# A change to a kernel

A Trainium2 kernel in raw Bass. Each change is traced through the code before it is run; then its result is given, and at the end why.

## The inputs

From the reference program:

~~~python
D_MODEL = 1024
BATCH = 1
SEQ = 512
DEPTH = 2
GRID_W = 64
CTX_LEN = 256
ROPE_THETA = 10000.0
NORM_EPS = 1e-6
SUBLN_EPS = 1e-5
LN_EPS = 1e-5
Q_BLOCK = 128
A_GROUPS = 8
A_WIDTH = D_MODEL // 2
A_GROUP_DIM = A_WIDTH // A_GROUPS
A_CHUNK = 128
B_HEADS = 4
B_HEAD_DIM = 64
B_V_DIM = 2 * B_HEAD_DIM
B_WIDTH = B_HEADS * B_V_DIM
B_QK = B_HEADS * 2 * B_HEAD_DIM
EVEN_IN = 3 * A_WIDTH + 2 * B_QK + 2 * B_WIDTH
EVEN_MIX = A_WIDTH + B_WIDTH
EVEN_SPLITS = (A_WIDTH, 2 * A_WIDTH, 3 * A_WIDTH, 3 * A_WIDTH + B_QK,
               3 * A_WIDTH + 2 * B_QK, 3 * A_WIDTH + 2 * B_QK + B_WIDTH)
C_HEADS = 8
C_NOPE = 128
C_ROPE = 64
C_V = 128
C_Q_RANK = 256
C_KV_RANK = 128
C_WIDTH = C_HEADS * C_V
ODD_IN = C_Q_RANK + C_KV_RANK + C_ROPE + C_WIDTH
ODD_SPLITS = (C_Q_RANK, C_Q_RANK + C_KV_RANK, C_Q_RANK + C_KV_RANK + C_ROPE)
N_EVEN = (DEPTH + 1) // 2
N_ODD = DEPTH // 2
F32 = jnp.float32
DEPTH_2 = 1
HEAD_DIM = 64
ATTN_HEADS = 8
ATTN_KV_HEADS = 2
RET_HEADS = 4
def setup_inputs(seed=0):
    out = dict(first_inputs(seed))
    for name, value in second_inputs(seed + 1).items():
        if name != "x":
            out[name + "_2"] = value
    return out
def setup_inputs(seed=0):
    import zlib
    import numpy as np
    out = dict(_drawn_inputs(seed))
    spreads = {}
    factors = {'norm_w': 7.422,
     'ada_b': 4.306,
     'a_bs': 8.0,
     'a_ln_w': 8.0,
     'a_ln_b': 8.0,
     'b_lq1': 7.433,
     'b_lk1': 3.922,
     'b_lq2': 64.0,
     'b_lk2': 7.066,
     'b_subln_w': 8.0,
     'c_q_norm_w': 8.0,
     'c_wq_b': 2.695,
     'c_kv_norm_w': 8.0,
     'b_ada_2': 4.392,
     'norm1_g_2': 3.706,
     'attn_q_norm_2': 8.0,
     'attn_k_norm_2': 8.0,
     'ret_gn_g_2': 5.265,
     'ret_gn_b_2': 8.0,
     'norm2_g_2': 2.753,
     'moe_b_grp_2': 6.347,
     'moe_b_exp_2': 8.0}
    for name, (base, spread) in spreads.items():
        noise = np.random.default_rng([zlib.crc32(name.encode()), seed]).standard_normal(out[name].shape)
        drawn = base * np.exp(spread * noise) if base else spread * noise
        out[name] = jnp.asarray(drawn.astype(out[name].dtype))
    for name, factor in factors.items():
        out[name] = (out[name] * factor).astype(out[name].dtype)
    return out
~~~

## The kernel

This version passes the check below. Parts that the changes do not touch are left out, as marked.

~~~python
from contextlib import ExitStack
import numpy as np
import concourse.bass as bass
from concourse import mybir
ALU = mybir.AluOpType
ACT = mybir.ActivationFunctionType
F32 = mybir.dt.float32
F32R = mybir.dt.float32r
AX = mybir.AxisListType.X
P = 128
D = 1024
KT = D // P
CTX, SEQ = 256, 512
TOK = CTX + SEQ
CT, LT = CTX // P, SEQ // P
NT = CT + LT
EPS, SUBLN_EPS, LN_EPS = 1e-6, 1e-5, 1e-5
LAM_INIT = 0.8 - 0.6 * 1.0
PIECE = 2048
RAW, SPLIT = 3, 4
# ... lines 21 to 29 left out
KB = 1024
# ... lines 31 to 35 left out
VEC = {}
_at = 0
for _name, _n in (("norm0", 8), ("norm1", 8), ("norm2", 8), ("ada0", 24), ("ada1", 24), ("ada2", 48),
                  ("spatial_b", 8), ("q_norm", 2), ("kv_norm", 1), ("decay", 8)):
# ... lines 40 to 45 stand in the diff
    def job(self, *name):
# ... lines 47 to 49 left out
    def piece(self, name, source, kind):
        self.pieces.append(dict(name=name, source=source, kind=kind, last=None))
    def finish(self):
        self.number = {p["name"]: g for g, p in enumerate(self.pieces)}
        self.splits = [p for p in self.pieces if p["kind"] == "split"]
# ... lines 55 to 59 left out
        self.xt = {j: n for n, j in enumerate(writers)}
def make_plan(src):
    plan = Plan()
    late = []
    def ada(layer, chunks):
        for c in chunks:
            late.append((layer, c, plan.job("ada", layer, c)))
    def stream_late():
        for layer, c, job in late:
# ... lines 69 to 72 left out
    def chunk(layer, what, c, jobs):
        for h in range(2):
            plan.piece((layer, what, h), src[layer][c, h], "split")
        for j in jobs:
            job = plan.job(layer, what, j)
        for p in plan.pieces[-2:]:
            p["last"] = job
        stream_late()
    tiles = range(NT)
    for c in range(4):
        plan.job("ada", 0, c)
    for kt in range(KT):
        plan.job("norm", "even", kt)
    chunk("even", "av", 1, tiles)
    ada(0, [4])
    chunk("even", "au", 0, tiles)
    ada(0, [5])
    chunk("even", "az", 2, tiles)
    ada(1, [0])
    chunk("even", "bv", 5, tiles)
# ... lines 93 to 95 left out
    chunk("even", "bz", 6, tiles)
# ... lines 97 to 106 left out
    for kt in range(4):
# ... lines 108 to 117 left out
    for kt in range(4, 8):
        plan.job("mix", "b", kt)
    chunk("eout", "o", 0, tiles)
    ada(1, [4])
    chunk("eout", "p", 1, tiles)
    ada(1, [5])
    lat = range(CT, NT)
# ... lines 125 to 140 stand in the diff
            if what == "q":
# ... lines 142 to 144 left out
            if what == "kv":
                for m in tiles:
                    job = plan.job("v", g, m)
            plan.pieces[-1]["last"] = job
# ... lines 149 to 151 left out
        for j in range(2):
            plan.job("rope", "qr", 2 * g + j)
        for u in range(2):
            plan.job("S", "odd", 16 * g + u)
        for u in range(16):
            plan.job("T", "odd", 16 * g + u)
# ... lines 158 to 182 stand in the diff
    for kt in range(2):
# ... lines 184 to 201 left out
    for kt in range(KT):
# ... lines 203 to 208 left out
    for kt in range(KT):
# ... lines 210 to 216 left out
def build(nc, src, out):
    plan = make_plan(src)
    jobs, pieces, splits, number = plan.jobs, plan.pieces, plan.splits, plan.number
# ... lines 220 to 224 left out
    with ExitStack() as stack:
        def sb(name, shape, dt=F32):
            return stack.enter_context(nc.sbuf_tensor(name, shape, dt))
        def sem(name):
            return stack.enter_context(nc.semaphore(name))
        raw = sb("raw", [P, RAW, PIECE])
        split_base = (nc.sbuf_base + 31) // 32 * 32
        whi = sb("whi", [P, SPLIT, PIECE], F32R)
        wlo = sb("wlo", [P, SPLIT, PIECE], F32R)
# ... lines 234 to 237 left out
        def at(name, base, offset, shape, dt=F32):
            return nc.alloc_sbuf_tensor_at(name, shape, dt, offset=base + offset)
        early = at("early", split_base, 0, [P, 8, PIECE])
# ... lines 241 to 246 left out
        ao = at("ao", g_base, 0, [P, NT, 512])
# ... lines 248 to 252 left out
        h_rows = at("h_rows", g_base, 12 * KB, [P, NT, D])
# ... lines 254 to 269 left out
        qa = at("qa", g_base, 0, [P, LT, 512])
        kk = at("kk", g_base, 8 * KB, [P, NT, 512])
        vr = at("vr", g_base, 20 * KB, [P, NT, 512])
        gr = at("gr", g_base, 32 * KB, [P, LT, 512])
        qr = at("qr", g_base, 40 * KB, [P, LT, 256])
# ... lines 275 to 300 left out
        ident = sb("ident", [P, P])
        rope_perm = sb("rope_perm", [P, P])
        cos_t = sb("cos_t", [P, SEQ])
        sin_t = sb("sin_t", [P, SEQ])
        vecs = sb("vecs", [P, VECS])
        cvec = sb("cvec", [P, 2, KT, 2])
        mod = [sb("mod0", [P, 24, 2]), sb("mod1", [P, 24, 2]), sb("mod2", [P, 48, 2])]
# ... lines 308 to 314 stand in the diff
        spatial_w = at("spatial_w", gate_base, 0, [P, 8, P])
# ... lines 316 to 324 stand in the diff
        weh = [whi[:, i, :] for i in range(SPLIT)] + [
            at("weh4", g_base, 0, [P, PIECE], F32R)[:], at("weh5", g_base, 36 * KB, [P, PIECE], F32R)[:]]
        wel = [wlo[:, i, :] for i in range(SPLIT)] + [
# ... lines 328 to 332 left out
        before = rc[:, P:2 * P]
# ... lines 334 to 346 left out
        rstd = stat[:, 6:12]
# ... lines 348 to 359 left out
        s_raw = [sem(f"s_raw{i}") for i in range(RAW)]
        s_hi, s_lo = sem("s_hi"), sem("s_lo")
        s_mm = [sem(f"s_mm{i}") for i in range(SLOTS)]
        s_ev = [sem(f"s_ev{i}") for i in range(SLOTS)]
        s_act, s_dve, s_pool = sem("s_act"), sem("s_dve"), sem("s_pool")
# ... lines 365 to 370 stand in the diff
        s_mod, s_half = sem("s_mod"), sem("s_half")
# ... lines 372 to 397 left out
        s_ew = [sem(f"s_ew{i}") for i in range(RAW)]
# ... lines 399 to 411 left out
        def filled(eng, *job):
            n = jobs[job]
            eng.wait_ge(s_mm[n % SLOTS], n // SLOTS + 1)
            return slot(job)
# ... lines 416 to 418 left out
        def ev(*job):
            return s_ev[jobs[job] % SLOTS], jobs[job] // SLOTS + 1
        def landed(eng, g):
            eng.wait_ge(s_raw[g % RAW], 16 * (g // RAW + 1))
        class Own:
            def __init__(self, eng, s):
                self.eng, self.s, self.count = eng, s, {}
            def free(self, ins, s=None):
                s = s or self.s
                if isinstance(s, tuple):
                    self.last = s
                else:
                    n = self.count[s.name] = self.count.get(s.name, 0) + 1
                    self.last = s, n
                ins.then_inc(self.last[0], 1)
# ... lines 434 to 442 left out
        def _(sp):
            sp.dma_start(cvec[:], src["cvec"]).then_inc(s_c, 16)
            sp.dma_start(vecs[:], src["vecs"]).then_inc(s_const, 16)
            sp.dma_start(ident[:], src["ident"]).then_inc(s_const, 16)
            for c in range(4):
                for h in range(2):
                    sp.dma_start(early[:, 2 * c + h, :], src["ada0"][c, h]).then_inc(s_early[c], 16)
            for g, p in enumerate(pieces):
                if g >= RAW:
                    old = pieces[g - RAW]
                    if old["kind"] == "split":
                        sp.wait_ge(s_hi, old["k"] + 1)
                        sp.wait_ge(s_lo, old["k"] + 1)
# ... lines 456 to 458 left out
                sp.dma_start(raw[:, g % RAW, 0:width], p["source"]).then_inc(s_raw[g % RAW], 16)
            sp.wait_ge(s_blocks, 1)
            blocks = sp.value_load(blocks_i[0:1, 41:42], min_val=8, max_val=BLOCKS)
            with sp.Fori(0, blocks) as j:
                e = sp.value_load(blocks_i[0:1, bass.ds(j, 1)], min_val=0, max_val=EXPERTS - 1)
                for i in range(PARTS):
                    sp.wait_ge(s_el, PARTS * j + i + 1)
                    sp.dma_start(raw[:, i % RAW, :], src["experts"][bass.ds(e, 1), i].rearrange("a p n -> (a p) n"))\
                        .then_inc(s_ew[i % RAW], 16)
            for m in range(LT):
                sp.wait_ge(s_fin, m + 1)
                sp.dma_start(out[P * m:P * m + P, :], h_rows[:, CT + m, :]).then_inc(s_out, 16)
            sp.wait_ge(s_out, 16 * LT)
        @block.gpsimd
        def _(pool):
# ... lines 474 to 488 stand in the diff
            powers(mv.rearrange("p (m c) -> p m c", c=2)[:, :, 1], mv.rearrange("p (m c) -> p m c", c=2)[:, :, 1],
# ... lines 490 to 503 left out
            for m in range(NT):
                pool.dma_start(h_rows[:, m, :], src["x"][m]).then_inc(s_xr, 16)
# ... lines 506 to 510 left out
            for m in range(LT):
                pool.dma_start(h_dram[m], h_rows[:, CT + m, :]).then_inc(s_spill, 16)
# ... lines 513 to 533 left out
            for m in range(LT):
                pool.dma_start(h_rows[:, CT + m, :], h_dram[m]).then_inc(s_hr, 16)
            for m in range(CT):
                pool.dma_start(h_rows[:, m, :], src["ctx2"][m]).then_inc(s_ctx2, 16)
            row_powers(2 * NT + 2 * LT, s_rs2)
            pool.wait_ge(s_first, LT)
            for m in range(LT):
                pool.dma_start(x2_dram[m], h_rows[:, CT + m, :]).then_inc(s_x2st, 16)
            pool.dma_start(gn[:], src["gn"]).then_inc(s_gnl, 16)
            for dst, name in ((cos_t, "cos_r"), (sin_t, "sin_r"), (subln, "qk_norm")):
                pool.dma_start(dst[:, 0:src[name].shape[-1]], src[name]).then_inc(s_rt, 16)
# ... lines 545 to 556 left out
            for m in range(LT):
                pool.dma_start(h_rows[:, CT + m, :], x2_dram[m]).then_inc(s_h3r, 16)
            pool.dma_start(rc[:], src["route_c"]).then_inc(s_rcl, 16)
            pool.dma_start(sin_t[:, 0:324], src["router"]).then_inc(s_rcl, 16)
            pool.dma_start(vecs[:, VEC["norm2"]], src["norm2_g"]).then_inc(s_rcl, 16)
# ... lines 562 to 566 left out
            with pool.Fori(blocks, BLOCKS + 1) as j:
                pool.dma_start(pair_dram[bass.ds(j * P, P), :], h_rows[:, CT, :]).then_inc(s_fill, 16)
            pool.dma_start(x2_dram[0], h_rows[:, CT, :]).then_inc(s_yst, 16)
# ... lines 570 to 586 left out
        def _(act):
            own = Own(act, s_act)
            made = [0]
            def split_high(upto):
                upto = upto if isinstance(upto, int) else plan.through[upto]
                while made[0] < min(upto, len(splits)):
# ... lines 593 to 595 left out
                    if k >= SPLIT:
                        filled(act, *splits[k - SPLIT]["last"])
                    own(nc.scalar.activation(whi[:, k % SPLIT, 0:w], raw[:, number[splits[k]["name"]] % RAW, 0:w],
                                         ACT.Copy), s_hi)
                    made[0] += 1
            act.wait_ge(s_c, 16)
            own(nc.scalar.activation(cvec[:], cvec[:], ACT.Silu), s_cvec)
            for m in list(range(CT, NT)) + list(range(CT)):
                act.wait_ge(s_x[m], 16)
# ... lines 605 to 610 stand in the diff
                evacuated(act, "norm", "even", kt)
                own(nc.scalar.activation(xth[:, kt, :], tmp[:, kt % 2, :], ACT.Copy), s_xhi)
            split_high(4)
            def chunk(c, layer, what, func, dst, after=None):
                split_high(2 * (c + 2))
                for m in range(NT):
                    v = filled(act, layer, what, m)
                    own(nc.scalar.activation(dst(m), v[:, 0:512], func), ev(layer, what, m))
# ... lines 619 to 676 left out
            def squares(tiles, ready, count):
# ... lines 678 to 684 stand in the diff
                    evacuated(act, "norm", stage, kt)
# ... lines 686 to 710 left out
            def exps(stage, u, pbuf, nb, scale):
# ... lines 712 to 715 left out
                own(nc.scalar.activation(pbuf[:, u % 3, :], slot(("S", stage, u))[:, 0:TOK], ACT.Exp, bias=st[:, 1:2],
                                         scale=scale, accum_out=st[:, 2:3]), ev("S", stage, u))
# ... lines 718 to 732 left out
                exps("odd", 16 * g, po, s_nbo, O_SCALE)
                exps("odd", 16 * g + 1, po, s_nbo, O_SCALE)
# ... lines 735 to 740 left out
                        exps("odd", u + 2, po, s_nbo, O_SCALE)
# ... lines 742 to 810 left out
            def high(j, i):
                act.wait_ge(s_ew[i % RAW], 32 * j + 16 * (i // RAW + 1))
                act.wait_ge(s_used, PARTS * j + i + 1)
                nc.scalar.activation(weh[i], raw[:, i % RAW, :], ACT.Copy).then_inc(s_eh, 1)
# ... lines 815 to 842 left out
            nc.scalar.activation(route[:, 29:30], half[:, 0:1], ACT.Copy).then_inc(s_hth, 1)
            nc.scalar.activation(route[:, 30:31], half[:, 0:1], ACT.Copy).then_inc(s_yev, 1)
# ... lines 845 to 850 left out
            block_of(last, False)
# ... lines 852 to 858 stand in the diff
            own = Own(dve, s_dve)
            made = [0]
            def split_low(upto):
                upto = upto if isinstance(upto, int) else plan.through[upto]
                while made[0] < min(upto, len(splits)):
# ... lines 864 to 877 stand in the diff
            def modulate(stage, layer, kt):
                v = filled(dve, "norm", stage, kt)
                sh = mod[layer][:, kt, :]
                own(nc.vector.tensor_scalar(tmp[:, kt % 2, CTX:TOK], v[:, 0:SEQ], scale_t[:, kt, 0:1], sh[:, 0:1],
                                            ALU.mult, ALU.add))
                own(nc.vector.tensor_scalar(tmp[:, kt % 2, 0:CTX], v[:, SEQ:TOK], scale_t[:, kt, 1:2], sh[:, 1:2],
                                        ALU.mult, ALU.add), ev("norm", stage, kt))
            def norm(stage, layer):
# ... lines 886 to 889 left out
                for kt in range(KT):
                    if kt + 1 < KT:
                        modulate(stage, layer, kt + 1)
                    evacuated(dve, "norm", stage, kt)
                    own(xt_low(("norm", stage, kt), kt, tmp[:, kt % 2, :]), s_xlo)
            dve.wait_ge(s_const, 32)
            dve.wait_ge(s_const2, 16 * 8)
            pr = tmp[:, 0, 0:128].rearrange("p (a b) -> p a b", a=2)
# ... lines 898 to 908 stand in the diff
            norm("even", 0)
            split_low(4)
            for m in range(NT):
                evacuated(dve, "even", "av", m)
# ... lines 913 to 943 left out
            for i, (what, dst, ready) in enumerate((("q", qt, s_q), ("k", kt_, s_k))):
# ... lines 945 to 949 left out
                for f in range(4):
                    v = filled(dve, "rope", what, f)
                    lat = dst[:, f, CTX:TOK]
# ... lines 953 to 1018 left out
            def normalise(tiles, ready, count, stored, total):
                dve.wait_ge(ready, count)
# ... lines 1021 to 1025 left out
            norm("odd", 1)
            split_low(("odd", "z"))
            for m in range(NT):
                evacuated(dve, "odd", "a", m)
                t = tmp[:, 0, 0:384]
                own(nc.vector.tensor_tensor(t, a_rows[:, m, 0:384], a_rows[:, m, 0:384], ALU.mult))
# ... lines 1032 to 1038 stand in the diff
                    own(nc.vector.tensor_scalar(a_rows[:, m, 0:256], a_rows[:, m, 0:256], osum[:, 12 + m:13 + m], None,
                                                ALU.mult))
# ... lines 1041 to 1043 left out
            qn, kvn = vecs[:, VEC["q_norm"]], vecs[:, VEC["kv_norm"]]
# ... lines 1045 to 1051 left out
            for kt in range(2):
                dve.wait_ge(s_ct_hi, kt + 1)
                own(nc.vector.tensor_tensor(cql[:, kt, :], cq_f[:, kt, :],
                                            cqh[:, kt, :].bitcast(F32), ALU.subtract), s_ct_lo)
            dve.wait_ge(s_ct_hi, 3)
            own(nc.vector.tensor_tensor(ckvl[:], ckv_f[:], ckvh[:].bitcast(F32), ALU.subtract), s_ct_lo)
            def rotate(job, lat, t, ready):
                v = filled(dve, *job)
                own(nc.vector.tensor_tensor(t, v[:, 0:SEQ], sin_t[:], ALU.mult), ev(*job))
# ... lines 1061 to 1067 stand in the diff
                own(nc.vector.tensor_reduce(st[:, 0:1], v[:, 0:TOK], AX, ALU.max))
                own(nc.vector.tensor_scalar(st[:, 1:2], st[:, 0:1], -scale, None, ALU.mult), nb)
            def scaled_out(stage, u, dst, n):
# ... lines 1071 to 1073 left out
                v = filled(dve, "O", stage, u)
# ... lines 1075 to 1081 stand in the diff
                    rotate(("rope", "qr", 2 * g + j), q_r[:, j, :], tmp[:, 0, 0:SEQ], s_qr)
                split_low(("kv", 1) if g == 0 else ("oout", "o"))
                maximum("odd", 16 * g, s_nbo, O_SCALE)
                maximum("odd", 16 * g + 1, s_nbo, O_SCALE)
                for u in range(16 * g, 16 * g + 16):
# ... lines 1087 to 1089 left out
                    scaled_out("odd", u, oo_rows[:, m, P * h:P * h + P], P)
# ... lines 1091 to 1097 stand in the diff
                    dve.wait_ge(s_xhi, plan.xt[("mix", stage, kt)] + 1)
                    own(nc.vector.tensor_tensor(xtl[:, kt, CTX:TOK], v[:, 0:SEQ], xth[:, kt, CTX:TOK].bitcast(F32),
                                                ALU.subtract), ev("mix", stage, kt))
            def add_out(stage, loaded, ready, nexts):
                dve.wait_ge(loaded, 16 * LT)
                for c, what in enumerate("op"):
                    split_low(nexts[c])
                    for m in range(CT, NT):
                        v = filled(dve, stage, what, m)
                        own(nc.vector.tensor_tensor(tmp[:, m % 2, 0:512], v[:, 0:512],
                                                    gate_rows[:, 0, 512 * c:512 * c + 512], ALU.mult), ev(stage, what, m))
# ... lines 1109 to 1115 stand in the diff
            dve.wait_ge(s_rs2, 2)
            dve.wait_ge(s_fw, 16)
            for m in range(CT, NT):
                own(nc.vector.tensor_scalar(h_rows[:, m, :], h_rows[:, m, :], rstd[:, m:m + 1], None, ALU.mult))
                own(nc.vector.tensor_tensor(h_rows[:, m, :], h_rows[:, m, :], final_w[:], ALU.mult), s_first)
            normalise(range(NT), s_rs2, 3, s_x2st, 16 * LT)
            norm("second", 2)
# ... lines 1123 to 1138 left out
            def head_norm(x, heads, powers, which):
                x = x.rearrange("p (h d) -> p h d", d=64)
                own(nc.vector.tensor_tensor(x, x, powers.unsqueeze(2).broadcast_to([P, heads, 64]), ALU.mult))
                own(nc.vector.tensor_tensor(x, x, subln[:, 64 * which:64 * which + 64].unsqueeze(1)
                                            .broadcast_to([P, heads, 64]), ALU.mult))
            split_low(("second", "kk"))
# ... lines 1145 to 1174 stand in the diff
            dve.wait_ge(s_lge, 1)
# ... lines 1176 to 1306 left out
            first = top_start = tmp[:, 1, 0:33]
# ... lines 1308 to 1342 left out
            def one_hot(j):
                for m in range(LT):
                    ins = nc.vector.tensor_scalar(hot[:, m, :], col, where[:, bass.ds(j * LT + m, 1)], None, ALU.is_equal)
                ins.then_inc(s_hot, 1)
            def low(j, i):
                dve.wait_ge(s_eh, PARTS * j + i + 1)
                nc.vector.tensor_tensor(wel[i], raw[:, i % RAW, :], weh[i].bitcast(F32), ALU.subtract).then_inc(s_el, 1)
            def turned(j):
                for h in range(2):
                    dve.wait_ge(s_xeh, 2 * j + h + 1)
                    at_h = slice(4 * h, 4 * h + 4)
                    nc.vector.tensor_tensor(xel[:, at_h, :], ps[:, 2 + h, :].rearrange("p (k n) -> p k n", k=4),
                                            xeh[:, at_h, :].bitcast(F32), ALU.subtract).then_inc(s_xel, 1)
            def block_of(j, nxt):
# ... lines 1357 to 1366 left out
                nc.vector.tensor_tensor(htl[:], ps[:, 4, :].rearrange("p (k n) -> p k n", k=4), hth[:].bitcast(F32),
                                        ALU.subtract).then_inc(s_htl, 1)
# ... lines 1369 to 1375 left out
            nc.vector.tensor_copy(route[:, 27:28], half[:, 0:1]).then_inc(s_el, RAW)
            nc.vector.tensor_copy(route[:, 28:29], half[:, 0:1]).then_inc(s_htl, 1)
# ... lines 1378 to 1400 left out
        def _(pe):
            order = iter(jobs)
            def begin(*job):
                assert next(order) == job, job
                n = jobs[job]
                if n >= SLOTS:
                    pe.wait_ge(s_ev[n % SLOTS], n // SLOTS)
# ... lines 1408 to 1424 stand in the diff
                                              cvec[:, 1 if layer == 2 else 0, kt, :], start=kt == 0, stop=kt == KT - 1)
                end(mm, "ada", layer, c)
            def parts(layer, what, h, k=4):
                p = splits[pieces[number[(layer, what, h)]]["k"]]
                pe.wait_ge(s_lo, p["k"] + 1)
                i = p["k"] % SPLIT
                return (whi[:, i, :].rearrange("p (k n) -> p k n", k=k), wlo[:, i, :].rearrange("p (k n) -> p k n", k=k))
            def three(v, a, b, first, last):
                nc.tensor.matmul(v, a[0], b[0], start=first, stop=False)
                nc.tensor.matmul(v, a[0], b[1], start=False, stop=False)
# ... lines 1435 to 1442 stand in the diff
                        wk = tuple(x[:, kt % 4, 0:n] for x in w[kt // 4])
                        mm = three(v[:, 0:n], xt(kt, slice(P * m, P * m + P)), wk, kt == 0, kt == KT - 1)
                    end(mm, layer, what, m)
            def columns(layer, what):
                w = [parts(layer, what, h) for h in range(2)]
                for f in range(4):
                    v = begin(layer, what, f)
                    for to, at in ((slice(0, SEQ), slice(CTX, TOK)), (slice(SEQ, TOK), slice(0, CTX))):
                        for kt in range(KT):
                            wk = tuple(x[:, kt % 4, P * f:P * f + P] for x in w[kt // 4])
                            mm = three(v[:, to], wk, xt(kt, at), kt == 0, kt == KT - 1)
                    end(mm, layer, what, f)
            def turn(job, source, cols):
                v = begin(*job)
                for rows_, to in zip(source, cols):
                    mm = nc.tensor.transpose(v[:, to:to + P], rows_, ident[:])
# ... lines 1459 to 1464 stand in the diff
            pe.wait_ge(s_const2, 16 * 8)
# ... lines 1466 to 1474 stand in the diff
            rows("even", "az", tiles)
            ada(1, 0)
            rows("even", "bv", tiles)
            pe.wait_ge(s_vn, NT)
            for g in range(8):
                v = begin("spatial", g)
                end(nc.tensor.matmul(v[:, 0:64 * NT].rearrange("p (n d) -> p n d", d=64), spatial_w[:, g, :],
                                     vv[:, :, 64 * g:64 * g + 64], start=True, stop=True), "spatial", g)
            ada(1, 1)
            rows("even", "bz", tiles)
# ... lines 1485 to 1541 left out
            def xt_ready(*job):
                pe.wait_ge(s_xlo, plan.xt[job] + 1)
            def norm(stage, count):
                pe.wait_ge(s_xn2, count)
                for kt in range(KT):
                    turn(("norm", stage, kt), [h_rows[:, m, P * kt:P * kt + P] for m in range(NT)], norm_cols)
# ... lines 1548 to 1557 stand in the diff
                turn(("turn", "cq", kt), [a_rows[:, m, P * kt:P * kt + P] for m in lat], lat_cols)
            turn(("turn", "ckv", 0), [a_rows[:, m, 256:384] for m in tiles], [P * m for m in tiles])
            turn(("turn", "kr", 0), [a_rows[:, m, 384:512] for m in tiles], [P * m for m in tiles])
            evacuated(pe, "turn", "kr", 0)
            def permute(job, x):
# ... lines 1563 to 1571 stand in the diff
                s(units[0])
                s(units[1])
                for i, u in enumerate(units):
# ... lines 1575 to 1586 left out
            def odd_scores(u, v):
                m, h = u % 16 // 4, u % 4
                half = slice(64 * (h % 2), 64 * (h % 2) + 64)
# ... lines 1590 to 1595 left out
            for g in range(2):
                k = splits[pieces[number[("q", g)]]["k"]]["k"]
                pe.wait_ge(s_lo, k + 1)
# ... lines 1599 to 1606 left out
                pe.wait_ge(s_lo, k + 1)
# ... lines 1608 to 1619 left out
                for j in range(2):
                    evacuated(pe, "q", g, 4 + j)
                    permute(("rope", "qr", 2 * g + j), q_r[:, j, :])
                for f in range(4):
                    evacuated(pe, "kv", g, f)
                for m in tiles:
                    evacuated(pe, "v", g, m)
                pe.wait_ge(s_kr, 1)
# ... lines 1628 to 1634 stand in the diff
                    mm = nc.tensor.matmul(v[:, P * kt:P * kt + P],
                                          mod[layer][:, first + kt, 0:1].broadcast_to([P, P]), ident[:],
                                          start=True, stop=True)
                end(mm, "gate", layer, n)
# ... lines 1639 to 1641 left out
                turn(("mix", "odd", kt), [oo_rows[:, m, P * kt:P * kt + P] for m in range(LT)], lat_cols)
# ... lines 1643 to 1660 stand in the diff
            turn(("turn", "ka", 0), [kk[:, m, 0:P] for m in tiles], [P * m for m in tiles])
            for kt in range(2):
                turn(("turn", "qr2", kt), [qr[:, m, P * kt:P * kt + P] for m in range(LT)], lat_cols)
                turn(("turn", "kr2", kt), [kk[:, m, 256 + P * kt:384 + P * kt] for m in tiles], [P * m for m in tiles])
            for kt in range(4):
                evacuated(pe, "turn", "qa", kt)
# ... lines 1667 to 1670 left out
            def gqa_scores(u, v):
                m, h = u // 8, u % 8
                half = slice(64 * (h // 4), 64 * (h // 4) + 64)
# ... lines 1674 to 1680 left out
            def decayed_scores(h, a):
                half = slice(64 * (h % 2), 64 * (h % 2) + 64)
# ... lines 1683 to 1752 left out
            def in_product(j, i0, bank):
                for i in range(2):
                    pe.wait_ge(s_xeh, 2 * j + i + 1)
                    pe.wait_ge(s_xel, 2 * j + i + 1)
                    pe.wait_ge(s_el, PARTS * j + i0 + i + 1 + RAW)
# ... lines 1758 to 1762 left out
            pe.wait_ge(s_lo, len(splits))
            nc.tensor.matmul(ps[:, 7, 0:1], ones, ones[:, 0:1], start=True, stop=True).then_inc(s_used, PARTS)
            def block_of(j, nxt):
# ... lines 1766 to 1780 left out
                for i in range(2):
                    pe.wait_ge(s_el, PARTS * j + 4 + i + 1 + RAW)
# ... lines 1783 to 1896 left out
~~~

## The check

Each version is built for the chip and then run in the instruction-level simulator with its race detector on. The run must end, and the outputs must be finite and agree with the reference within bounds. A version can fail by a data race, a semaphore race, a deadlock, NaN or inf, wrong values, a read of memory that it has not written, or a refusal by the build. The simulator fills memory that was never written with NaN and refuses most reads of bytes that still belong to an earlier tile.

## Change 1, to the kernel above

~~~diff
--- before.py
+++ after.py
@@ -40,6 +40,8 @@
     VEC[_name] = slice(_at, _at + _n)
     _at += _n
 VECS = _at
+def with_context(layer, c):
+    return layer == 0 or c < 4
 class Plan:
     def __init__(self):
         self.jobs, self.pieces = {}, []
@@ -125,16 +127,16 @@
     for kt in range(KT):
         plan.job("norm", "odd", kt)
     chunk("odd", "a", 0, tiles)
-    ada(2, [0, 1])
+    ada(2, [0])
     chunk("odd", "z", 1, lat)
     for kt in range(2):
         plan.job("turn", "cq", kt)
     plan.job("turn", "ckv", 0)
     plan.job("turn", "kr", 0)
     plan.job("rope", "kr", 0)
+    ada(2, [1])
+    chunk("odd", "y", 2, lat)
     ada(2, [2])
-    chunk("odd", "y", 2, lat)
-    ada(2, [3])
     for g in range(2):
         for what, n in (("q", 6), ("kv", 4)):
             plan.piece((what, g), src[what][g], "split")
@@ -158,25 +160,26 @@
             if u + 2 < 16:
                 plan.job("S", "odd", 16 * g + u + 2)
             plan.job("O", "odd", 16 * g + u)
-        ada(2, [4 + g])
+        ada(2, [3 + g])
     plan.job("gate", 1, 0)
     for kt in range(KT):
         plan.job("mix", "odd", kt)
     chunk("oout", "o", 0, lat)
+    ada(2, [5])
+    chunk("oout", "p", 1, lat)
     ada(2, [6])
-    chunk("oout", "p", 1, lat)
-    ada(2, [7])
     for kt in range(KT):
         plan.job("norm", "second", kt)
     chunk("second", "qa", 0, lat)
+    ada(2, [7])
+    chunk("second", "kk", 1, tiles)
     ada(2, [8])
-    chunk("second", "kk", 1, tiles)
+    chunk("second", "vr", 2, tiles)
     ada(2, [9])
-    chunk("second", "vr", 2, tiles)
+    chunk("second", "gr", 3, lat)
     ada(2, [10])
-    chunk("second", "gr", 3, lat)
+    chunk("second", "qr", 4, lat)
     ada(2, [11])
-    chunk("second", "qr", 4, lat)
     for kt in range(4):
         plan.job("turn", "qa", kt)
     plan.job("turn", "ka", 0)
@@ -308,7 +311,7 @@
         scale_t = sb("scale_t", [P, KT, 2])
         tmp = sb("tmp", [P, 2, TOK])
         stat = sb("stat", [P, 192])
-        half = sb("half", [P, 44])
+        half = sb("half", [P, 2])
         gate_base = (nc.sbuf_base + 31) // 32 * 32
         sb("gate_region", [P, 2 * KB])
         gate_rows = at("gate_rows", gate_base, 0, [P, 2, D])
@@ -316,9 +319,10 @@
         ln_w = at("ln_w", gate_base, 4 * KB, [P, 512])
         ln_b = at("ln_b", gate_base, 6 * KB, [P, 512])
         misc_base = (nc.sbuf_base + 31) // 32 * 32
-        sb("misc_region", [P, 256])
+        sb("misc_region", [P, 512])
         lamv = at("lamv", misc_base, 0, [P, 4, 64])
-        junk = at("junk", misc_base, 0, [P, 512], mybir.dt.bfloat16)
+        acc = at("acc", misc_base, 0, [P, 512])
+        junk = tmp[:, 1, 512:768].bitcast(mybir.dt.bfloat16)
         final_w = at("final_w", gate_base, 4 * KB, [P, D])
         gn = at("gn", gate_base, 4 * KB, [P, 2, 512])
         subln = sb("subln", [P, P])
@@ -365,6 +369,7 @@
         s_const, s_const2 = sem("s_const"), sem("s_const2")
         s_c = sem("s_c")
         s_x = [sem(f"s_x_{m}") for m in range(NT)]
+        s_acc, s_acc0 = sem("s_acc"), sem("s_acc0")
         s_early = [sem(f"s_early{c}") for c in range(4)]
         s_cvec, s_ss, s_rstd, s_xn = sem("s_cvec"), sem("s_ss"), sem("s_rstd"), sem("s_xn")
         s_xhi, s_xlo = sem("s_xhi"), sem("s_xlo")
@@ -474,15 +479,16 @@
             own = Own(pool, s_pool)
             for m in list(range(CT, NT)) + list(range(CT)):
                 pool.dma_start(h_rows[:, m, :], src["x"][m]).then_inc(s_x[m], 16)
-            nc.gpsimd.memset(half[:], -0.5).then_inc(s_half, 1)
+            nc.gpsimd.memset(half[:, 0:1], -0.5).then_inc(s_half, 1)
+            nc.gpsimd.memset(half[:, 1:2], 1.0).then_inc(s_half, 1)
             for dst, name in ((rope_perm, "rope_perm"), (cos_t, "cos_t"), (sin_t, "sin_t"), (spatial_w, "spatial_w"),
                               (ln_w, "ln_w"), (ln_b, "ln_b"), (lamv, "lamv"), (subln, "subln")):
                 pool.dma_start(dst[:], src[name]).then_inc(s_const2, 16)
             def powers(dst, source, n, eps, ready):
                 own(nc.gpsimd.tensor_scalar(dst, source, 1.0 / n, eps, ALU.mult, ALU.add))
                 own.wait()
-                nc.gpsimd.tensor_tensor(dst, dst, half[:, 0:dst.shape[1]], ALU.pow).then_inc(ready, 1)
-            pool.wait_ge(s_half, 1)
+                nc.gpsimd.tensor_tensor(dst, dst, half[:, 0:1].broadcast_to([P, dst.shape[1]]), ALU.pow).then_inc(ready, 1)
+            pool.wait_ge(s_half, 2)
             pool.wait_ge(s_ss, NT)
             powers(rstd, ss, D, EPS, s_rstd)
             pool.wait_ge(s_ag, NT)
@@ -605,6 +611,9 @@
                 spare = ao[:, 0:2, :].rearrange("p a b -> p (a b)")
                 own(nc.scalar.activation(spare, h_rows[:, m, :], ACT.Square, accum_out=ss[:, m:m + 1]), s_ss)
                 act.wait_ge(s_ss, (m - CT) % NT + 1)
+            act.wait_ge(s_rstd, 1)
+            for m in range(NT):
+                own.free(nc.scalar.activation(h_rows[:, m, :], h_rows[:, m, :], ACT.Copy, scale=rstd[:, m:m + 1]), s_xn)
             filled(act, "ada", 0, 3)
             split_high(2)
             for kt in range(KT):
@@ -678,7 +687,7 @@
                 for m in tiles:
                     act.wait_ge(ready, count(m))
                     for h in range(2):
-                        own(nc.scalar.activation(junk[:], h_rows[:, m, 512 * h:512 * h + 512], ACT.Square,
+                        own(nc.scalar.activation(junk, h_rows[:, m, 512 * h:512 * h + 512], ACT.Square,
                                                  accum_out=ss2[:, h, m:m + 1]), s_sq)
             def norm_high(stage):
                 for kt in range(KT):
@@ -852,7 +861,7 @@
             for m in range(LT):
                 act.wait_ge(s_x4, m + 1)
                 for h in range(2):
-                    own(nc.scalar.activation(junk[:], h_rows[:, CT + m, 512 * h:512 * h + 512], ACT.Square,
+                    own(nc.scalar.activation(junk, h_rows[:, CT + m, 512 * h:512 * h + 512], ACT.Square,
                                              accum_out=ss2[:, h, CT + m:CT + m + 1]), s_sq)
         @block.vector
         def _(dve):
@@ -864,14 +873,46 @@
                     k = made[0]
                     w = splits[k]["source"].shape[-1]
                     dve.wait_ge(s_hi, k + 1)
-                    own(nc.vector.tensor_tensor(wlo[:, k % SPLIT, 0:w], raw[:, number[splits[k]["name"]] % RAW, 0:w],
-                                            whi[:, k % SPLIT, 0:w].bitcast(F32), ALU.subtract), s_lo)
+                    g = number[splits[k]["name"]]
+                    own(nc.vector.tensor_tensor(wlo[:, k % SPLIT, 0:w], raw[:, g % RAW, 0:w],
+                                                whi[:, k % SPLIT, 0:w].bitcast(F32), ALU.subtract), s_lo)
                     made[0] += 1
+                    while g + 1 < len(pieces) and pieces[g + 1]["kind"] == "raw":
+                        add_up(*pieces[g + 1]["name"][1:3])
+                        g += 2
+            summed = []
+            def sums(w, layer, parts):
+                for dst, cond in parts:
+                    cv = cvec[:, 1 if layer == 2 else 0, :, cond]
+                    own(nc.vector.tensor_scalar(dst, w[0][:, 0, :], cv[:, 0:1], None, ALU.mult))
+                    for kt in range(1, KT):
+                        ins = nc.vector.scalar_tensor_tensor(dst, w[kt // 4][:, kt % 4, :], cv[:, kt:kt + 1], dst,
+                                                             ALU.mult, ALU.add)
+                        if kt < KT - 1:
+                            own(ins)
+                return ins
+            def add_up(layer, c):
+                w = []
+                for h in range(2):
+                    g = number[("ada", layer, c, h)]
+                    landed(dve, g)
+                    w.append(raw[:, g % RAW, :].rearrange("p (k n) -> p k n", k=4))
+                if with_context(layer, c):
+                    before_this = [j for j in summed if with_context(*j)]
+                    if before_this:
+                        filled(dve, "ada", *before_this[-1])
+                    own(sums(w, layer, ((acc[:], 0),)))
+                    own(sums(w, layer, ((w[0][:, 0, :], 1),)), s_acc)
+                else:
+                    own(sums(w, layer, ((w[0][:, 0, :], 0),)), s_acc)
+                summed.append((layer, c))
             def ada(layer, c):
                 v = filled(dve, "ada", layer, c)
-                b = vecs[:, VEC[f"ada{layer}"]][:, 4 * c:4 * c + 4].unsqueeze(2).broadcast_to([P, 4, 2])
-                own(nc.vector.tensor_tensor(mod[layer][:, 4 * c:4 * c + 4, :], v[:, 0:8].rearrange("p (a b) -> p a b", b=2),
-                                        b, ALU.add), ev("ada", layer, c))
+                n = 2 if with_context(layer, c) else 1
+                b = vecs[:, VEC[f"ada{layer}"]][:, 4 * c:4 * c + 4].unsqueeze(2).broadcast_to([P, 4, n])
+                own(nc.vector.tensor_tensor(mod[layer][:, 4 * c:4 * c + 4, 0:n],
+                                            v[:, 0:8].rearrange("p (a b) -> p a b", b=2)[:, :, 0:n], b, ALU.add),
+                    ev("ada", layer, c))
             def xt_low(stage, kt, source):
                 dve.wait_ge(s_xhi, plan.xt[stage] + 1)
                 return nc.vector.tensor_tensor(xtl[:, kt, :], source, xth[:, kt, :].bitcast(F32), ALU.subtract)
@@ -898,11 +939,12 @@
             own(nc.vector.tensor_tensor(pr, lamv[:, 0:4:2, :], lamv[:, 1:4:2, :], ALU.mult))
             own(nc.vector.tensor_reduce(lam2, pr, AX, ALU.add), s_lam0)
             dve.wait_ge(s_lam0, 1)
-            order = list(range(CT, NT)) + list(range(CT))
-            dve.wait_ge(s_rstd, 1)
-            for m in order:
-                own(nc.vector.tensor_scalar(h_rows[:, m, :], h_rows[:, m, :], rstd[:, m:m + 1], None,
-                                        ALU.mult), s_xn)
+            dve.wait_ge(s_cvec, 1)
+            for c in (2, 3):
+                dve.wait_ge(s_early[c], 32)
+                w = [early[:, 2 * c + h, :].rearrange("p (k n) -> p k n", k=4) for h in range(2)]
+                own(sums(w, 0, ((ao[:, c, :], 0),)))
+                own(sums(w, 0, ((w[0][:, 0, :], 1),)), s_acc0)
             for c in range(4):
                 ada(0, c)
             split_low(2)
@@ -1032,7 +1074,6 @@
                 own(nc.vector.tensor_reduce(osum[:, m:m + 1], t[:, 0:256], AX, ALU.add))
                 own(nc.vector.tensor_reduce(osum[:, 6 + m:7 + m], t[:, 256:384], AX, ALU.add), s_ao)
             ada(2, 0)
-            ada(2, 1)
             dve.wait_ge(s_cp, 2)
             for m in range(NT):
                 if m >= CT:
@@ -1061,7 +1102,7 @@
                 own(nc.vector.tensor_tensor(lat, lat, cos_t[:], ALU.mult))
                 own(nc.vector.tensor_tensor(lat, lat, t, ALU.add), ready)
             rotate(("rope", "kr", 0), kr_t[:, CTX:TOK], cq_f[:, 0, :], s_kr)
-            ada(2, 2)
+            ada(2, 1)
             def maximum(stage, u, nb, scale):
                 st = soft[:, u % 4, :]
                 v = filled(dve, "S", stage, u)
@@ -1075,7 +1116,7 @@
                 own(nc.vector.tensor_scalar(dst, v[:, 0:n], st[:, 3:4], None, ALU.mult), ev("O", stage, u))
             for i in range(2):
                 dve.wait_ge(s_y[i], 16 * 4)
-            ada(2, 3)
+            ada(2, 2)
             for g in range(2):
                 split_low(("kv", g))
                 for j in range(2):
@@ -1091,7 +1132,7 @@
                     if g == 1 and u % 4 == 3:
                         dve.wait_ge(s_yin[m % 2], 16 * (m // 2 + 1))
                         own(nc.vector.tensor_tensor(oo_rows[:, m, :], oo_rows[:, m, :], y_in[:, m % 2, :], ALU.mult), s_oy)
-                ada(2, 4 + g)
+                ada(2, 3 + g)
             def mix_low(stage):
                 for kt in range(KT):
                     v = filled(dve, "mix", stage, kt)
@@ -1109,7 +1150,7 @@
                         h = h_rows[:, m, 512 * c:512 * c + 512]
                         own(nc.vector.tensor_tensor(h, h, tmp[:, m % 2, 0:512], ALU.add), ready)
                     if stage == "oout":
-                        ada(2, 6 + c)
+                        ada(2, 5 + c)
             mix_low("odd")
             evacuated(dve, "gate", 1, 0)
             add_out("oout", s_hr, s_h2, (("oout", "p"), ("second", "qa")))
@@ -1145,30 +1186,31 @@
             for m in range(LT):
                 evacuated(dve, "second", "qa", CT + m)
                 head_squares(qa[:, m, :], 8, osum[:, 8 * m:8 * m + 8])
-            ada(2, 8)
+            ada(2, 7)
             split_low(("second", "vr"))
             for m in range(NT):
                 evacuated(dve, "second", "kk", m)
                 head_squares(kk[:, m, 0:P], 2, osum[:, 32 + 2 * m:34 + 2 * m])
-            ada(2, 9)
+            ada(2, 8)
             split_low(("second", "gr"))
             dve.wait_ge(s_rt, 16 * 3)
             dve.wait_ge(s_sp, 1)
             for m in range(LT):
                 head_norm(qa[:, m, :], 8, osum[:, 8 * m:8 * m + 8], 0)
                 spin(qa[:, m, :], 8, m, tmp[:, 0, 0:512])
-            ada(2, 10)
+            ada(2, 9)
             split_low(("second", "qr"))
             for m in range(NT):
                 head_norm(kk[:, m, 0:P], 2, osum[:, 32 + 2 * m:34 + 2 * m], 1)
                 if m >= CT:
                     spin(kk[:, m, 0:P], 2, m - CT, tmp[:, 0, 0:P])
                     spin(kk[:, m, 256:512], 4, m - CT, tmp[:, 0, 0:256])
-            ada(2, 11)
+            ada(2, 10)
             split_low(("sout", "o"))
             for m in range(LT):
                 evacuated(dve, "second", "qr", CT + m)
                 spin(qr[:, m, :], 4, m, tmp[:, 0, 0:256], s_qn)
+            ada(2, 11)
             dec = vecs[:, VEC["decay"]]
             own(nc.vector.tensor_scalar(lg, dec, -1.0, None, ALU.mult))
             own(nc.vector.tensor_tensor(lg, lg, dec, ALU.max), s_lg)
@@ -1408,17 +1450,27 @@
                 return slot(job)
             def end(ins, *job):
                 ins.then_inc(s_mm[jobs[job] % SLOTS], 1)
+            added = []
             def ada(layer, c):
                 v = begin("ada", layer, c)
-                w = []
-                for h in range(2):
+                if (layer, c) >= (0, 2):
                     if layer == 0 and c < 4:
-                        pe.wait_ge(s_early[c], 32)
-                        w.append(early[:, 2 * c + h, :].rearrange("p (k n) -> p k n", k=4))
-                        continue
-                    g = number[("ada", layer, c, h)]
-                    landed(pe, g)
-                    w.append(raw[:, g % RAW, :].rearrange("p (k n) -> p k n", k=4))
+                        pe.wait_ge(s_acc0, c - 1)
+                        sums = (ao[:, c, :], early[:, 2 * c, 0:512])
+                    else:
+                        pe.wait_ge(s_acc, len(added) + 1)
+                        added.append(c)
+                        g = number[("ada", layer, c, 0)]
+                        first = raw[:, g % RAW, 0:512]
+                        sums = (acc[:], first) if with_context(layer, c) else (first,)
+                    for f in range(4):
+                        for cond, x in enumerate(sums):
+                            mm = nc.tensor.matmul(v[:, 2 * f + cond:2 * f + cond + 1], x[:, P * f:P * f + P], half[:, 1:2],
+                                                  start=True, stop=True)
+                    end(mm, "ada", layer, c)
+                    return
+                pe.wait_ge(s_early[c], 32)
+                w = [early[:, 2 * c + h, :].rearrange("p (k n) -> p k n", k=4) for h in range(2)]
                 for f in range(4):
                     for kt in range(KT):
                         mm = nc.tensor.matmul(v[:, 2 * f:2 * f + 2], w[kt // 4][:, kt % 4, P * f:P * f + P],
@@ -1435,8 +1487,21 @@
                 return nc.tensor.matmul(v, a[1], b[0], start=False, stop=last)
             def xt(kt, at):
                 return xth[:, kt, at], xtl[:, kt, at]
-            def rows(layer, what, tiles, n=512):
+            def rows(layer, what, tiles, n=512, made=None):
                 w = [parts(layer, what, h) for h in range(2)]
+                tiles = list(tiles)
+                if made:
+                    two, tiles = tiles[0:2], tiles[2:]
+                    v = {}
+                    for m, kts in ((two[0], range(0, 6)), (two[1], range(0, 6)), (two[0], (6, 7)), (two[1], (6, 7))):
+                        if m not in v:
+                            v[m] = begin(layer, what, m)
+                        for kt in kts:
+                            pe.wait_ge(s_xlo, plan.xt[made[kt]] + 1)
+                            wk = tuple(x[:, kt % 4, 0:n] for x in w[kt // 4])
+                            mm = three(v[m][:, 0:n], xt(kt, slice(P * m, P * m + P)), wk, kt == 0, kt == KT - 1)
+                        if kt == KT - 1:
+                            end(mm, layer, what, m)
                 for m in tiles:
                     v = begin(layer, what, m)
                     for kt in range(KT):
@@ -1459,6 +1524,7 @@
                 end(mm, *job)
             norm_cols = [SEQ + P * m for m in range(CT)] + [P * m for m in range(LT)]
             pe.wait_ge(s_cvec, 1)
+            pe.wait_ge(s_half, 2)
             for c in range(4):
                 ada(0, c)
             pe.wait_ge(s_const, 32)
@@ -1466,9 +1532,8 @@
             pe.wait_ge(s_xn, NT)
             for kt in range(KT):
                 turn(("norm", "even", kt), [h_rows[:, m, P * kt:P * kt + P] for m in range(NT)], norm_cols)
-            pe.wait_ge(s_xlo, plan.xt[("norm", "even", KT - 1)] + 1)
             tiles = range(NT)
-            rows("even", "av", tiles)
+            rows("even", "av", tiles, made=[("norm", "even", kt) for kt in range(KT)])
             ada(0, 4)
             rows("even", "au", tiles)
             ada(0, 5)
@@ -1548,10 +1613,8 @@
             lat = range(CT, NT)
             lat_cols = [P * m for m in range(LT)]
             norm("odd", NT)
-            pe.wait_ge(s_xlo, 16)
-            rows("odd", "a", tiles)
+            rows("odd", "a", tiles, made=[("norm", "odd", kt) for kt in range(KT)])
             ada(2, 0)
-            ada(2, 1)
             rows("odd", "z", lat)
             pe.wait_ge(s_cn, NT)
             for kt in range(2):
@@ -1563,9 +1626,9 @@
                 v = begin(*job)
                 end(nc.tensor.matmul(v[:, 0:SEQ], rope_perm[:], x, start=True, stop=True), *job)
             permute(("rope", "kr", 0), kr_t[:, CTX:TOK])
+            ada(2, 1)
+            rows("odd", "y", lat)
             ada(2, 2)
-            rows("odd", "y", lat)
-            ada(2, 3)
             def attend(stage, units, score, keys_n, v_of, n):
                 def s(u):
                     score(u, begin("S", stage, u))
@@ -1628,7 +1691,7 @@
                 pe.wait_ge(s_qr, 2 * g + 2)
                 attend("odd", range(16 * g, 16 * g + 16), odd_scores, NT,
                        lambda u, a: v_o[:, a, P * (u % 4):P * (u % 4) + P], P)
-                ada(2, 4 + g)
+                ada(2, 3 + g)
             def gate(layer, first, n=0):
                 v = begin("gate", layer, n)
                 for kt in range(KT):
@@ -1643,18 +1706,18 @@
             evacuated(pe, "mix", "odd", KT - 1)
             for c, what in enumerate("op"):
                 rows("oout", what, lat)
-                ada(2, 6 + c)
+                ada(2, 5 + c)
             norm("second", 2 * NT)
-            pe.wait_ge(s_xlo, 24)
-            rows("second", "qa", lat)
+            rows("second", "qa", lat, made=[("norm", "second", kt) for kt in range(KT)])
+            ada(2, 7)
+            rows("second", "kk", tiles)
             ada(2, 8)
-            rows("second", "kk", tiles)
+            rows("second", "vr", tiles)
             ada(2, 9)
-            rows("second", "vr", tiles)
+            rows("second", "gr", lat)
             ada(2, 10)
-            rows("second", "gr", lat)
+            rows("second", "qr", lat, 256)
             ada(2, 11)
-            rows("second", "qr", lat, 256)
             pe.wait_ge(s_qn, LT)
             for kt in range(4):
                 turn(("turn", "qa", kt), [qa[:, m, P * kt:P * kt + P] for m in range(LT)], lat_cols)
~~~

### Trace

1. Hunks in order.
   - `with_context` is new.
   - The plan shifts the layer-2 ada jobs one slot later.
   - `half` shrinks to [P,2], with column 1 holding 1.0.
   - `acc` [P,512] takes the `misc` region over `lamv`. `junk` moves to `tmp[:,1,512:768]`.
   - Semaphores `s_acc` and `s_acc0` are added.
   - Pool issues two memsets and a broadcast `pow` operand.
   - ACT takes over the even normalisation of `h_rows` and `s_xn`.
   - DVE gets `sums`, `add_up` and a partial `ada`, and forms the early chunks 2 and 3.
   - PE `ada` sums over partitions with a ones column.
   - `rows` gains `made`, which waits on `s_xlo` per kt. It is used for even, odd and second and replaces waits of 8, 16 and 24.

2. `half`: does PE read column 1 before it is written? Two memsets each raise `s_half`, and PE executes `pe.wait_ge(s_half, 2)` before its first `ada`. Pool waits for 2 as well. This closes.

3. Early chunks. DVE waits `s_early[c]` 32 and `s_cvec` 1, writes `ao[:, c, :]` for c = 2 and 3, then rewrites `early[:, 2c, 0:512]` in place at equal addresses.
   - ACT's `spare` is `ao[:, 0:2, :]`, so the tiles are disjoint.
   - PE waits `s_acc0` for `c - 1`, which is 1 and then 2, one increment per chunk.
   - `whi` overlays `early`, but ACT runs `filled(act, "ada", 0, 3)` before `split_high(2)`. The order holds.

4. Arithmetic of the new ada. DVE folds kt with `cv[:, kt:kt + 1]`. PE computes `x[:, P*f:P*f+P].T @ half[:, 1:2]`, which sums the partitions into column 2f+cond. Each column is a single matmul with start and stop set. A later `first_mm` clears only bits in the bank, not data, as the Trainium skill's PSUM page states, so finished columns survive. With n = 1, DVE reads only the even columns, all of which were written. The values agree with the old form.

5. `acc` against `lamv`. DVE reads `lamv` before `norm("even", 0)`, and the first `add_up` is inside `split_low(4)` after it. Reuse of `acc` is guarded by `filled(dve, "ada", *before_this[-1])`. Whether hidden lines read context columns of `mod[2]` for c >= 4, now unwritten, cannot be seen. The printed `gate` reads only `0:1`.

6. First stream trip: does `add_up(0, 4)` block itself? Pieces 0 to 3 are av and au; 4 and 5 are the raw ada pair, in slots 1 and 2. They wait for splits 1 and 2, which both engines make before `add_up`. Piece 7 waits for the ada job, which PE reaches after av. No cycle is found there.

7. ACT's normalisation waits `s_rstd` 1 and raises `s_xn` NT = 6 times. PE still waits `s_xn` NT before the transposes. ACT had already waited every `s_x[m]`. For `junk`, `add_out` stays in columns 0:512 of `tmp`, and `modulate` comes after `normalise` has waited for the row powers.

8. `rows(..., made=...)`, even: PE waits `s_xlo >= plan.xt[("norm","even",kt)] + 1`. The old line used the same expression at kt 7 for the whole stage. The even norm is the first writer, so xt runs 0 to 7 and the waits run 1 to 8. DVE's `norm` raises `s_xlo` once per kt, so 8 is reached. Two groups are open at once, in the slots of av 0 and av 1, which are separate jobs. Even passes.

9. Do `plan.xt` and `s_xlo` still agree in later stages? `xt` is `{j: n for n, j in enumerate(writers)}`, and it serves as the running count for `s_xhi`: `xt_low` waits `s_xhi` for `plan.xt[stage] + 1`. `mix_low` waits `s_xhi` for `plan.xt[("mix", stage, kt)] + 1`, with stage "odd". So the eight odd mix jobs are members of `writers`. The list builder is left out, but these indices must follow execution order for `s_xhi` to work.

10. Which writers raise `s_xlo`? In `norm`: `own(xt_low(...), s_xlo)`. In `mix_low` the low write ends with `ev("mix", stage, kt)`, so it raises the slot semaphore and not `s_xlo`. The old PE lines show the same count: `pe.wait_ge(s_xlo, 16)` after the odd norm and `pe.wait_ge(s_xlo, 24)` after the second. That is eight per norm and none for mixes. Had the even mixes counted too, the old 16 would have been met before any odd `xtl` write, which the passing version could not rely on.

11. Odd, by hand. The plan has eight mix jobs between the even and odd norms, named ("mix","a"/"b"). If they are in `writers`, as the odd ones are, xt for ("norm","odd",0) is 16. PE then waits `s_xlo >= 17` for kt 0 and 24 for kt 7. The odd norm takes `s_xlo` only from 9 to 16, so kt 0 already blocks.

12. Suppose instead the even mixes are not in `writers`. Odd xt is then 8 to 15 and the waits 9 to 16 are met. The printed odd mixes next take 16 to 23, so ("norm","second",kt) is 24 to 31. PE then waits 25 to 32 in `rows("second", "qa", ...)`, where DVE raises `s_xlo` only to 24. The first trip, kt 0, needs 25. It blocks under this reading as well.

13. Could a later increment release it? DVE next runs `evacuated(dve, "second", "qa", ...)` or, in odd, `evacuated(dve, "odd", "a", m)`. Both need the matmuls PE is holding back. The next stage's norm lies behind that. So PE waits on DVE and DVE waits on PE, on every schedule.

14. Remaining places: `s_acc` on PE counts with `len(added) + 1`, in the same ada order that the plan streams. `half[:, 0:1].broadcast_to` keeps the -0.5 exponent. No earlier fault is found in these.

15. Weighing: the wait derived from `plan.xt` counts mix writers, while `s_xlo` counts norms only. It holds for the even stage and cannot be met later, most likely first in the odd `a` product and at the latest in the second `qa`. The forecast is a deadlock, certain rather than schedule-dependent.

Verdict before the run: it deadlocks (chance of passing: 4 in 100).

### Result

The version deadlocked.

~~~text
DeadlockException: Deadlock detected!
simulate(): machine quiescent with 45 timeline(s) still parked — deadlock:
  core 0 I-1418: parked on SemWait { wait: SyncWait { sync_type: semaphore, id: 105, ant_name: Some("s_mm0"), wait_mode: sem_ge_imm, wait_value: Some(51), wait_reg: None }, receive_overhead_ns: 8 }
  core 0 I-239: parked on SemWait { wait: SyncWait { sync_type: semaphore, id: 107, ant_name: Some("s_mm2"), wait_mode: sem_ge_imm, wait_value: Some(52), wait_reg: None }, receive_overhead_ns: 0 }
  core 0 I-4140: parked on SemWait { wait: SyncWait { sync_type: semaphore, id: 109, ant_name: Some("s_ev0"), wait_mode: sem_ge_imm, wait_value: Some(51), wait_reg: None }, receive_overhead_ns: 7 }
  core 0 I-544: parked on SemWait { wait: SyncWait { sync_type: semaphore, id: 163, ant_name: Some("s_ao"), wait_mode: sem_ge_imm, wait_value: Some(6), wait_reg: None }, receive_overhead_ns: 35 }
  core 0 I-8854: parked on SemWait { wait: SyncWait { sync_type: semaphore, id: 136, ant_name: Some("s_xlo"), wait_mode: sem_ge_imm, wait_value: Some(17), wait_reg: None }, receive_overhead_ns: 29 }
[cut]
~~~

## Trying a fix

Step 11 found it: I-8854's `s_xlo` wait of 17 is odd kt 0, while norms supply 16; the list is cut. The repair must count norm jobs only, which the one line in `rows` does for all three stages. `xt_ready` has no printed caller, so it stays.

~~~diff
--- before.py
+++ after.py
@@ -1498,5 +1498,5 @@
                             v[m] = begin(layer, what, m)
                         for kt in kts:
-                            pe.wait_ge(s_xlo, plan.xt[made[kt]] + 1)
+                            pe.wait_ge(s_xlo, [j for j in jobs if j[0] == "norm"].index(made[kt]) + 1)
                             wk = tuple(x[:, kt % 4, 0:n] for x in w[kt // 4])
                             mm = three(v[m][:, 0:n], xt(kt, slice(P * m, P * m + P)), wk, kt == 0, kt == KT - 1)
~~~

`jobs` keeps plan order, so the waits become 1 to 8, 9 to 16 and 17 to 24, and each is met by the low write of its own kt. The kt 7 waits equal the old 8, 16 and 24. The risk is a second fault behind the odd stage: a later `add_up` ordered behind a wait on its own ada job, or a left-out read of the context columns of `mod[2]` that are no longer written. Neither shows in the printed lines, so a pass is likely. Chance of passing: 88 in 100.

The patched version passed the check.

The run confirms that waits of 1 to 8, 9 to 16 and 17 to 24 can all be met, and no second fault appeared; the patched version was not run on a chip. The patch cures the fault: each product waits for the `xtl` write of its own `kt`, with no added order and nothing of the change given up. A base count passed in `made` by the three calls of `rows` that use it would serve as well, if the guard `if made:` became `if made is not None:`, since the even stage's base is 0.

## Why change 1 failed

The rule, from the code: a wait must use the count of its own semaphore's increments. `plan.xt` numbers the increments of `s_xhi`, mixes included. Before the change the fixed values 16 and 24 counted the low writes of the norms alone. The Trainium skill's page on debugging hangs lists an unsatisfiable semaphore wait among the causes, so a chip would hang too (not run).

The trace in hindsight. The forecast was right, and step 11 decided it. Step 13 has one slip: "DVE next runs `evacuated`". After the odd norm, `split_low(("odd", "z"))` stands before it, and after the second norm so does `split_low(("second", "kk"))`, with left-out lines ahead of that one; the blocking conclusion stands. The result settles the doubt between steps 11 and 12: the odd index is 16, so eight writers besides the even norms precede it, most likely the even mixes, and the alternative numbering of step 12 does not apply. Step 11's name "a" for a mix, and step 6's reason for piece 7, rested on left-out lines. Step 10 argued from the old constants that the even mixes do not raise `s_xlo`; the pass of the patched version, whose waits count norms only, agrees with it.

To carry over. When a fixed semaphore wait is replaced by one computed from a plan's index, check that the index counts the same events that increment that semaphore, at a later stage as well as the first, where two counts can coincide.
